# A change to a kernel

A Trainium2 kernel in raw Bass. Each change is traced through the code before it is run; then its result is given, and at the end why.

## The inputs

From the reference program:

~~~python
D_MODEL = 1024
BATCH = 1
SEQ = 512
DEPTH = 1
DEC_BATCH = 8
DEC_SEQ = 8
PAST_LEN = 2048
PAGE_SIZE = 128
NORM_EPS = 1e-6
SSM_D_INNER = 2 * D_MODEL
SSM_HEAD_DIM = 64
SSM_N_HEADS = SSM_D_INNER // SSM_HEAD_DIM
SSM_N_GROUPS = 8
SSM_D_STATE = 128
SSM_CONV_WIDTH = 4
SSM_CONV_DIM = SSM_D_INNER + 2 * SSM_N_GROUPS * SSM_D_STATE
SSM_BC_WIDTH = SSM_N_GROUPS * SSM_D_STATE
SSM_CHUNK = 128
ATTN_HEAD_DIM = 64
ATTN_N_HEADS = D_MODEL // ATTN_HEAD_DIM
ATTN_N_KV_HEADS = 4
ATTN_Q_PER_KV = ATTN_N_HEADS // ATTN_N_KV_HEADS
ATTN_Q_WIDTH = ATTN_N_HEADS * ATTN_HEAD_DIM
ATTN_KV_WIDTH = ATTN_N_KV_HEADS * ATTN_HEAD_DIM
WINDOW = 128
ROPE_THETA = 10000.0
PEER_N_KEYS = 128
PEER_N_EXPERTS = PEER_N_KEYS * PEER_N_KEYS
PEER_HEADS = 8
PEER_QUERY_DIM = 128
PEER_HALF_DIM = PEER_QUERY_DIM // 2
PEER_TOPK = 16
PEER_BLOCK = 128
IN_SPLIT_SIZES = (SSM_D_INNER, SSM_CONV_DIM, SSM_N_HEADS, ATTN_Q_WIDTH, ATTN_KV_WIDTH, ATTN_KV_WIDTH, D_MODEL, D_MODEL)
~~~

The reference program's inputs, by name, type and shape:

~~~text
x_prompt: float32 [1, 512, 1024]
x_sample: float32 [8, 8, 1024]
state_conv: float32 [1, 8, 3, 4096]
state_ssm: float32 [1, 8, 32, 64, 128]
cache_k_window: float32 [1, 8, 128, 4, 64]
cache_v_window: float32 [1, 8, 128, 4, 64]
norm_mix_w: float32 [1, 1024]
w_in: float32 [1, 1024, 9760]
conv_w: float32 [1, 4, 4096]
conv_b: float32 [1, 4096]
dt_bias: float32 [1, 32]
a_log: float32 [1, 32]
d_skip: float32 [1, 32]
ssm_norm_w: float32 [1, 2048]
w_ssm_out: float32 [1, 2048, 1024]
attn_sinks: float32 [1, 16]
w_attn_out: float32 [1, 1024, 1024]
w_out: float32 [1, 1024, 1024]
norm_ffn_w: float32 [1, 1024]
peer_w_q: float32 [1, 1024, 1024]
peer_sub_keys: float32 [1, 2, 128, 64]
peer_u: float32 [1, 16384, 1024]
peer_v: float32 [1, 16384, 1024]
norm_final_w: float32 [1024]
~~~

## The kernel

This version passes the check below. Parts that the changes do not touch are left out, as marked.

~~~python
from contextlib import ExitStack
import concourse.bass as bass
from concourse import mybir
import numpy as np
F32 = mybir.dt.float32
F32R = mybir.dt.float32r
U32 = mybir.dt.uint32
ALU = mybir.AluOpType
ACT = mybir.ActivationFunctionType
AX = mybir.AxisListType
P = 128
D = 1024
KD = D // P
SEQ = 512
SB, SL = 8, 8
NS = SB * SL
T = SEQ + NS
HT = T // 2
CHUNKS = SEQ // P
NC = CHUNKS + 1
INNER = 2 * D
CI = INNER // P
NH, HP, NG = 32, 64, 8
# ... lines 24 to 27 left out
UA = UNITS + SB // 2
GA_AT = UA - 2 * KD
PU = CHUNKS * NG
SU = NC * NG
# ... lines 32 to 39 left out
N_DT = 0
N_XBC = 1
N_Z = N_XBC + CX
N_QKV = N_Z + CI
N_GA = N_QKV + 12
N_ATT = N_GA + KD
N_SSM = N_ATT + KD
# ... lines 47 to 66 left out
P_DT, P_XBC, P_QKV = N_DT, N_XBC, N_Z
P_ATT = P_QKV + 12
P_SSM = P_ATT + KD
P_OUT = P_SSM + 2 * KD
P_PQ = P_OUT + KD
P_SHIFT = N_PQ - P_PQ
# ... lines 73 to 77 left out
class Idx:
    def __init__(self, base, i=0, stride=0):
        self.b, self.i, self.s = base, i, stride
        self.par = base % 2
        if isinstance(i, int):
            base, i, stride = base + i * stride, 0, 0
        self.v = base + i * stride if stride else base
        self.half = base // 2 + i * (stride // 2) if stride else base // 2
        self.first = not stride and base < 2
        self.quart = (self.b - N_V) // 4 + i * (stride // 4)
def plus(n, k):
    return Idx(n.b + k, n.i, n.s)
def slot_of(n):
    return n.b % 2 if n.b < N_V else (2, 3, 1, 0)[(n.b - N_V) % 4]
# ... lines 92 to 110 left out
def at(t, i):
    if isinstance(i, int):
# ... lines 113 to 116 left out
def chunk(c):
    return (c * P, P) if not isinstance(c, int) or c < CHUNKS else (SEQ, NS)
def tokens_of(c):
    return (c * P, P) if c < CHUNKS else (DT, P)
def dram(t, i):
    if isinstance(i, int):
        return t[i]
    return t[bass.ds(i, 1)].rearrange("a p c -> (a p) c")
def dram3(t, i):
    if isinstance(i, int):
        return t[:, i]
    return t[:, bass.ds(i, 1)].rearrange("p a i t -> (p a) i t")
def build(nc, xT, wt, pu, pv, consts, params, subk, conv_in, ropes, amask, smask, s_in, kct, kc, vc,
# ... lines 130 to 136 left out
    with ctx:
# ... lines 138 to 161 left out
        whi = [put(split_r, f"whi{i}", [P, KD, P], F32R) for i in range(2)]
        wlo = [put(split_r, f"wlo{i}", [P, KD, P], F32R) for i in range(2)]
        HH = put(h_r, "h_hi", [P, KD, T], F32R)
        HL = put(h_r, "h_lo", [P, KD, T], F32R)
# ... lines 166 to 217 left out
        S = put(s_r, "state", [P, INNER])
# ... lines 219 to 251 left out
        SC = [put(a_r, f"scores{i}", [P, 4, 2 * WIN]) for i in range(2)]
        AM4 = [put(a_r, f"att_small{i}", [P, 6, 4]) for i in range(2)]
        z_r = over(r2)
        ATT = put(z_r, "att", [P, KD, T])
# ... lines 256 to 292 left out
        whi += [put(e_r, f"whi{i}", [P, KD, P], F32R) for i in (2, 3)]
        wlo += [put(e_r, f"wlo{i}", [P, KD, P], F32R) for i in (2, 3)]
# ... lines 295 to 302 left out
        PS = [ctx.enter_context(nc.psum_tensor(f"ps{i}", [P, 512], F32)) for i in range(8)]
# ... lines 304 to 331 left out
        hi_done, split_ready, tile_done = sem("hi_done"), sem("split_ready"), sem("tile_done")
        slot_used = [sem(f"slot_used{i}") for i in range(2)]
# ... lines 334 to 336 left out
        dve_own = sem("dve_own")
# ... lines 338 to 345 left out
        y_ready, y_used, sd_ready, s_ready = [sem(n) for n in ("y_ready", "y_used", "sd_ready", "s_ready")]
        bms_ready, ubs_ready, off_ready, s0d_ready, cs_ready, cs_used = [
            sem(n) for n in ("bms_ready", "ubs_ready", "off_ready", "s0d_ready", "cs_ready", "cs_used")]
# ... lines 349 to 360 left out
        ga_half, ga_used, sig_ready = [sem(n) for n in ("ga_half", "ga_used", "sig_ready")]
# ... lines 362 to 373 left out
        def _(sp):
            def load(n, src):
                if not n.first:
                    sp.wait_ge(split_ready, n.v - 1)
                sp.dma_start(raw[n.par][:, :], src).then_inc(raw_in[n.par], 16)
# ... lines 379 to 381 left out
            with sp.Fori(1, ahead) as i:
# ... lines 383 to 421 left out
            for v in range(2 * NG):
# ... lines 423 to 425 left out
                sp.wait_ge(cs_used, 2 * v + 2)
# ... lines 427 to 435 left out
            load(Idx(N_QKV + 4), dram(wt, N_QKV + 4))
            load(Idx(N_QKV + 5), dram(wt, N_QKV + 5))
            load(Idx(N_QKV + 6), dram(wt, N_QKV + 6))
            with sp.Fori((N_QKV + 5) // 2 + 1, (N_GA + 3) // 2) as i:
# ... lines 440 to 455 left out
            with sp.Fori((N_GA + 5) // 2, N_V // 2) as i:
# ... lines 457 to 460 left out
            def load_v(n, v):
                sp.dma_start(raw[slot_of(n)][:, :], dram(v_tiles, v)).then_inc(v_in[slot_of(n)], 16)
# ... lines 463 to 467 left out
            for j in range(2, 4):
                sp.wait_ge(split_ready, N_V + j - 3)
                load_v(Idx(N_V + j), j)
            with sp.Fori(1, ET // 4) as i:
                for j in range(4):
                    n = Idx(N_V + j, i, 4)
                    sp.wait_ge(split_ready, n.v - 3)
                    load_v(n, i * 4 + j)
        @block.gpsimd
        def _(pool):
            def low(n):
                slot = slot_of(n)
                pool.wait_ge(hi_done, n.v + 1)
                hi = whi[slot][:, :, :].rearrange("p k c -> p (k c)")
                lo = wlo[slot][:, :, :].rearrange("p k c -> p (k c)")
                pool.tensor_tensor(lo, raw[n.par][:, :], hi.bitcast(F32), ALU.subtract).then_inc(split_ready, 1)
# ... lines 484 to 490 left out
            with pool.Fori(0, (N_Z + 1) // 2) as i:
# ... lines 492 to 527 left out
            low(Idx(N_QKV + 2))
            with pool.Fori((N_QKV + 3) // 2, N_GU // 2) as i:
# ... lines 530 to 547 left out
        def _(pe):
            def project(n, p, xh, xl, k0=0, first=True, last=True, norm=None, l0=0):
                slot = slot_of(n)
                pe.wait_ge(split_ready, n.v + 1)
                if first and not p.first:
                    pe.wait_ge(slot_used[p.par], p.half)
                for k in range(KD):
                    if norm is not None:
                        pe.wait_ge(h_ready, norm * KD + k + 1)
                    for w, x in ((whi, xh), (whi, xl), (wlo, xh)):
                        for h in range(2):
                            mm = pe.matmul(PS[2 * p.par + h][:, 0:HT], w[slot][:, k, :],
                                           x[:, k0 + k + (l0 if x is xl else 0), h * HT:(h + 1) * HT],
                                           start=first and k == 0 and w is whi and x is xh,
                                           stop=last and k == KD - 1 and w is wlo)
                mm.then_inc(tile_done, 1)
            def square_sum(count, buf, start=False, stop=False):
                pe.wait_ge(sq_ready, count + 1)
                for h in range(2):
                    mm = pe.matmul(PS[4 + h][:, 0:HT], ONES[:, :], SQ[buf][:, h * HT:(h + 1) * HT],
# ... lines 568 to 575 left out
            project(Idx(N_DT), Idx(P_DT), HH, HL, norm=0)
            for k in range(2):
                project(Idx(N_XBC + k), Idx(P_XBC + k), HH, HL)
            with pe.Fori(1, CX // 2 - 2) as i:
                for k in range(2):
                    project(Idx(N_XBC + k, i, 2), Idx(P_XBC + k, i, 2), HH, HL)
# ... lines 582 to 588 left out
            for k in range(2):
                project(Idx(N_Z - 4 + k), Idx(P_QKV - 4 + k), HH, HL)
# ... lines 591 to 601 left out
            for k in range(2):
                project(Idx(N_Z - 2 + k), Idx(P_QKV - 2 + k), HH, HL)
# ... lines 604 to 628 left out
            def scores_cb(u):
# ... lines 630 to 633 left out
                if u >= 3:
                    pe.wait_ge(y_used, u - 2)
# ... lines 636 to 659 left out
            def past_part(g, i):
                w, b = divmod(i, SB)
                v, lo = 2 * g + w, 256 + P * w + SL * b
                if i == 0:
                    pe.wait_ge(y_used, PU + g - 2)
# ... lines 665 to 670 left out
            def new_part(g, i):
# ... lines 672 to 676 left out
                if b == 0 and q >= 2:
                    pe.wait_ge(cs_used, q - 1)
# ... lines 679 to 682 left out
            def project_z(m, past=None, new=None):
                n = Idx(N_Z + m)
                slot = slot_of(n)
                pe.wait_ge(split_ready, n.v + 1)
                for h in range(2):
                    if m:
                        pe.wait_ge(zs_ready, 2 * m + h - 1)
                    for k in range(KD):
                        for i, (w, x) in enumerate(((whi, HH), (whi, HL), (wlo, HH))):
                            mm = pe.matmul(PS[2 + h][:, 0:HT], w[slot][:, k, :], x[:, k, h * HT:(h + 1) * HT],
                                           start=k == 0 and i == 0, stop=k == KD - 1 and i == 2)
                        if k == KD - 1:
                            mm.then_inc((z_half, tile_done)[h], 1)
                        if k % 4 == 3:
                            for j in range(8 * h + k - 3, 8 * h + k + 1):
                                if past is not None:
                                    past_part(past, j)
                                if new is not None:
# ... lines 701 to 705 left out
                for r in range(4):
                    h = 4 * g + r
                    out = bank(u)[64 * (r % 2):64 * (r % 2) + 64, P * (r // 2):P * (r // 2) + NS]
                    mm = pe.matmul(out, XDT[0:NS, h * HP:(h + 1) * HP], SEG[u % 2][0:NS, r, 0:NS],
                                   start=True, stop=True)
                mm.then_inc(y_ready, 1)
                if g < NG - 1:
                    project_z(2 * g + 1, past=g + 1)
                    scores_cb(u + 1)
                    project_z(2 * g + 2, new=g)
                else:
                    project_z(2 * g + 1, new=g)
            for k in range(2):
                p = Idx(P_QKV - 2 + k)
                pe.wait_ge(slot_used[p.par], p.half + 1)
            pe.wait_ge(silu_done, CI + 2)
            turn_x(0)
            turn_b(0)
            pe.wait_ge(acum_copied, 1)
            pe.wait_ge(silu_done, CX)
            scores_cb(0)
            turn_x(1)
            turn_b(1)
            for u in range(PU):
                unit(u)
            pe.wait_ge(mt_ready, PU + 1)
            project_z(0, past=0)
            for g in range(NG):
# ... lines 734 to 742 stand in the diff
            for k in (10, 11):
                p = Idx(P_QKV + k)
                pe.wait_ge(slot_used[p.par], p.half + 1)
            pe.wait_ge(rope_done, 10)
            for c in range(NC):
                t0, L = chunk(c)
                for k in range(2):
                    lo = (c % 2) * 2 * P + k * P
                    pe.transpose(PS[4 + c // 2][0:L, lo:lo + P], VT[k][:, t0:t0 + L], ident)
            for k in range(2):
                pe.transpose(PS[7][:, k * P:(k + 1) * P], KP[:, k, SEQ:SEQ + WIN], ident)
                mm = pe.transpose(PS[7][0:NS, (2 + k) * P:(3 + k) * P], KP[:, k, WIN + SEQ:WIN + T], ident)
            mm.then_inc(v_turned, 1)
            def scores_sample(u):
                pe.wait_ge(blk_staged, 1)
                pe.wait_ge(cache_in[u - UNITS], 64)
                for k in range(2):
                    b = 2 * (u - UNITS) + k
                    for g in range(AKV):
                        a, o = 64 * (g % 2), 32 * g
                        lhs = QS[a:a + 64, b, (g // 2) * 32:(g // 2) * 32 + 32]
                        ps = PS[2 * (u % 2) + k][o:o + 32, :]
                        pe.matmul(ps[:, 0:WIN], lhs, KCS[b][a:a + 64, g // 2, :], start=True, stop=True)
                        mm = pe.matmul(ps[:, WIN:WIN + NS], lhs, KP[a:a + 64, g // 2, WIN + SEQ:WIN + T],
                                       start=True, stop=True)
                mm.then_inc(sc_ready, 1)
            def scores(u):
                n, g = divmod(u, AKV)
                if u >= 2:
                    pe.wait_ge(sc_used, u - 1)
                if u >= UNITS:
                    scores_sample(u)
                    return
                a = 64 * (g % 2)
                for r in range(4):
                    lo = (r % 2) * 2 * WIN
                    mm = pe.matmul(PS[2 * (g % 2) + r // 2][:, lo:lo + 2 * WIN],
                                   QT[a:a + 64, (g // 2) * 4 + r, n * P:(n + 1) * P],
                                   KP[a:a + 64, g // 2, n * P:n * P + 2 * WIN], start=True, stop=True)
                mm.then_inc(sc_ready, 1)
# ... lines 783 to 793 left out
                    for r in range(4):
                        mm = pe.transpose(PS[4 + half][:, r * P:(r + 1) * P],
                                          SC[u % 2][:, r, half * WIN:(half + 1) * WIN], ident)
                mm.then_inc(pt_ready, 1)
            def values(u):
                n, g = divmod(u, AKV)
                pe.wait_ge(pt_copied, u + 1)
                if u >= UNITS:
                    v = u - UNITS
                    pe.wait_ge(o_done, UNITS // 2 + v)
                    for k in range(2):
                        for g in range(AKV):
                            a, o, q = 64 * (g % 2), 64 * k + 32 * (g // 2), P * k + 32 * g
                            out = PS[6][a:a + 64, o:o + 32]
                            pe.matmul(out, VCS[2 * v + k][:, g * DH:(g + 1) * DH], PT[:, 0, q:q + 32],
                                      start=True, stop=False)
                            mm = pe.matmul(out, VK[0:NS, NC, g * DH:(g + 1) * DH], PT[0:NS, 1, q:q + 32],
                                           start=False, stop=True)
                    mm.then_inc(pv_ready, 1)
                    return
                if u and g % 2 == 0:
                    pe.wait_ge(o_done, u // 2)
                a = 64 * (g % 2)
                for half in range(2):
                    mm = pe.matmul(PS[6][a:a + 64, :], VK[:, n + half, g * DH:(g + 1) * DH],
                                   PT[:, half, :], start=half == 0, stop=half == 1)
                mm.then_inc(pv_ready, 1)
            def gate_half(u):
                m, h = divmod(u - GA_AT, 2)
# ... lines 823 to 843 stand in the diff
            def group_sums(g, first=False):
                pe.wait_ge(zsq_ready, g * 2 + 2)
                if not first:
                    pe.wait_ge(zstd, g)
                for k in range(2):
                    for h in range(2):
                        mm = pe.matmul(PS[4 + h][:, 0:HT], ONES[:, :], SQZ[k][:, h * HT:(h + 1) * HT],
                                       start=k == 0, stop=k == 1)
                    mm.then_inc(zsq_used, 1)
            group_sums(0, first=True)
            pe.wait_ge(o_done, UNITS // 2 + SB // 2)
            for k in range(2):
                project(Idx(N_ATT + k), Idx(P_ATT + k), OH, OL)
                group_sums(k + 1)
            with pe.Fori(1, KD // 2 - 1) as i:
                for k in range(2):
                    project(Idx(N_ATT + k, i, 2), Idx(P_ATT + k, i, 2), OH, OL)
                    group_sums(i * 2 + (k + 1))
            for k in range(2):
                project(Idx(N_ATT + KD - 2 + k), Idx(P_ATT + KD - 2 + k), OH, OL)
                if k == 0:
                    group_sums(KD - 1)
            with pe.Fori(0, KD // 2) as i:
                for j in range(2):
                    n = [Idx(N_SSM + 3 * j + k, i, 6) for k in range(3)]
                    project(n[0], Idx(P_SSM + 2 * j, i, 4), HH, HL)
                    p = Idx(P_SSM + 2 * j + 1, i, 4)
                    if j == 0:
                        pe.wait_ge(yn_done, NG // 2)
                    project(n[1], p, YHA, YL, last=False)
                    if j == 0:
                        pe.wait_ge(yn_done, NG)
                    project(n[2], p, YHB, YL, first=False, l0=KD)
            pe.wait_ge(merged, KD)
            for k in range(2):
                project(Idx(N_OUT + k), Idx(P_OUT + k), MH, ML)
            square_sum(KD, 0, start=True)
            with pe.Fori(1, KD // 2) as i:
                for k in range(2):
                    project(Idx(N_OUT + k, i, 2), Idx(P_OUT + k, i, 2), MH, ML)
                    square_sum(i * 2 + (KD - 1 + k), 1 - k)
            square_sum(2 * KD - 1, 1, stop=True)
            def key_scores(h, k, p, first=False):
                pe.wait_ge(slot_used[p.par], p.half + 1)
# ... lines 888 to 897 left out
            def single(n):
                p, slot = plus(n, -P_SHIFT), slot_of(n)
                pe.wait_ge(split_ready, n.v + 1)
                pe.wait_ge(slot_used[p.par], p.half)
                for k in range(KD):
                    for w, x in ((whi, HH), (whi, HL), (wlo, HH)):
                        mm = pe.matmul(PS[2 * p.par][:, 0:DT], w[slot][:, k, :], x[:, k, 0:DT],
                                       start=k == 0 and w is whi and x is HH, stop=k == KD - 1 and w is wlo)
                mm.then_inc(tile_done, 1)
            def query(n, norm=None):
                project(n, plus(n, -P_SHIFT), HH, HL, norm=norm)
# ... lines 909 to 915 left out
            with pe.Fori(0, 2) as i:
                for j in range(2):
                    n = Idx(N_PQ + 5 + 3 * j, i, 6)
                    single(n)
                    single(plus(n, 1))
                    key_scores(i * 2 + (2 + j), j, plus(n, -1 - P_SHIFT))
                    query(plus(n, 2))
            for j in range(2):
                n = Idx(N_PQ + 17 + 3 * j)
                single(n)
                single(plus(n, 1))
                key_scores(6 + j, j, plus(n, -1 - P_SHIFT))
                if j == 0:
                    query(plus(n, 2))
# ... lines 930 to 943 left out
            for k in range(KD):
                for x in (HH, HL):
                    mm = pe.matmul(PS[4 + k // 4][:, k % 4 * P:(k % 4 + 1) * P],
                                   x[:, k, DT:T].bitcast(F32), ident, start=x is HH, stop=x is HL)
            mm.then_inc(hs_ready, 1)
            turn_parts(1, first=True)
            with pe.Fori(2, NC) as r:
# ... lines 951 to 965 left out
            def gate_turn(t, n, par, first=False):
                gates(t, first=first)
                for x in range(2 - par):
                    single(plus(n, x))
            for t in range(4):
                gate_turn(t, Idx(N_GU + (0, 2, 3, 5)[t]), t % 2, first=t == 0)
            with pe.Fori(0, BLOCKS // 2) as i:
# ... lines 973 to 975 left out
            with pe.Fori(0, LATE_U // 2) as i:
                for k in range(2):
                    single(Idx(N_LU + k, i, 2))
            def down(n, v, first=False):
                s = slot_of(n)
                b = (n.b - N_V) % 4
                pe.wait_ge(split_ready, n.v + 1)
                pe.wait_ge(act_ready, v + 1)
                order = (1, 3, 4, 5, 6, 7, 2, 0) if first else range(KD)
                for d in order:
                    if first and d in (0, 2):
                        p = Idx(N_V - 1 - P_SHIFT - (d == 2))
                        pe.wait_ge(slot_used[p.par], p.half + 1)
                    for w, x in ((whi, ACH), (whi, ACL), (wlo, ACH)):
                        mm = pe.matmul(PS[d][:, 0:DT], w[s][:, d, :], x[b][:, :],
                                       start=first and w is whi and x is ACH, stop=False)
                mm.then_inc(tile_done, 1)
            for j in range(4):
                down(Idx(N_V + j), j, first=j == 0)
            with pe.Fori(1, ET // 4 - 1) as i:
# ... lines 996 to 998 left out
            def last_block(d):
                for j in range(1, 4):
                    s = slot_of(Idx(N_ALL - 4 + j))
                    for w, x in ((whi, ACH), (whi, ACL), (wlo, ACH)):
                        mm = pe.matmul(PS[d][:, 0:DT], w[s][:, d, :], x[j][:, :], start=False,
                                       stop=j == 3 and w is wlo)
                mm.then_inc(sums_ready, 1)
            pe.wait_ge(split_ready, N_ALL)
# ... lines 1007 to 1025 left out
        def _(act):
            def halves(dst, p, func, **kw):
                for h in range(2):
                    ins = act.activation(dst[:, h * HT:(h + 1) * HT], PS[2 * p.par + h][:, 0:HT], func, **kw)
                return ins
            def norm(turn, src, before=None):
# ... lines 1032 to 1038 left out
                for h in range(2):
                    ins = act.activation(TMP[0][:, h * HT:(h + 1) * HT], PS[4 + h][:, 0:HT], ACT.Sqrt,
# ... lines 1041 to 1050 left out
            def high(n, lag=2):
                slot = slot_of(n)
                if lag:
                    act.wait_ge(tile_done, n.v - lag + 1)
                if n.b < N_V:
                    act.wait_ge(raw_in[n.par], n.half * 16 + 16)
                else:
                    act.wait_ge(v_in[slot], n.quart * 16 + 16)
                act.activation(whi[slot][:, :, :].rearrange("p k c -> p (k c)"), raw[slot][:, :], ACT.Copy)\
# ... lines 1060 to 1066 left out
            for h in range(2):
                ins = act.activation(DV[0:NH, h * HT:(h + 1) * HT], PS[h][0:NH, 0:HT], ACT.Identity,
                                     bias=Q[0:NH, Q_DTB:Q_DTB + 1])
            ins.then_inc(slot_used[0], 1)
# ... lines 1071 to 1073 left out
            def fill(n, m, k, first=False):
                high(plus(n, 2))
                if not first:
                    act.wait_ge(conv_done, m - 1)
                lo, hi = PS[2 * n.par], PS[2 * n.par + 1]
                act.activation(PB[k][:, 3:3 + HT], lo[:, 0:HT], ACT.Copy)
                act.activation(PB[k][:, 3 + HT:3 + SEQ], hi[:, 0:SEQ - HT], ACT.Copy)
                act.activation(SBF[k][:, :, 3:3 + SL],
                               hi[:, SEQ - HT:HT].rearrange("p (b j) -> p b j", b=SB), ACT.Copy)
                if not first:
                    act.wait_ge(silu_done, m - 1)
                for h in range(2):
                    ins = act.activation(CO[k][:, h * HT:(h + 1) * HT], (lo, hi)[h][:, 0:HT], ACT.Identity,
                                         bias=Q[:, bass.ds(m + Q_CB, 1)], scale=Q[:, bass.ds(m * 4 + (Q_CW + 3), 1)])
                ins.then_inc(slot_used[n.par], 1)
# ... lines 1089 to 1091 left out
            def conv_pair(i, tile0, fst, prev):
                for k in range(2):
                    n = Idx(N_XBC + k, i, 2)
                    fill(n, i * 2 + k, k, first=fst)
                    if k == 1 or prev is not None:
# ... lines 1097 to 1099 left out
            with act.Fori(1, CI // 2) as i:
                conv_pair(i, (UX, 0), False, (UX, 0))
            conv_pair(CI // 2, (UB, CI), False, (UX, 0))
            with act.Fori(CI // 2 + 1, CX // 2 - 1) as i:
# ... lines 1104 to 1106 left out
            act.activation(ACT_[:, 0:SEQ], PS[4][0:NH, :], ACT.Copy)
            act.activation(ACT_[:, SEQ:T], PS[5][0:NH, 0:NS], ACT.Copy).then_inc(acum_copied, 1)
# ... lines 1109 to 1141 left out
            def take_b(j):
# ... lines 1143 to 1147 left out
                act.activation(BTK[0:L, 2 * q:2 * q + 2, :],
                               PS[0 if c == CHUNKS else 3][0:L, 0:2 * P].rearrange("p (g n) -> p g n", g=2),
                               ACT.Copy).then_inc(b_taken, 1)
            def z_tile(m):
                if m >= 2:
                    act.wait_ge(yz_ready, m - 1)
                for h in range(2):
                    act.wait_ge((z_half, tile_done)[h], (m, N_Z + m)[h] + 1)
                    act.activation(TMP[m % 2][:, h * HT:(h + 1) * HT], PS[2 + h][:, 0:HT], ACT.Silu)\
# ... lines 1157 to 1162 left out
            for u in range(SU):
# ... lines 1164 to 1167 left out
                if u < SU - 1:
# ... lines 1169 to 1173 left out
                if u >= PU and u < SU - 1:
                    z_tile(2 * (u - PU) + 2)
            act.wait_ge(y_used, SU)
# ... lines 1177 to 1182 left out
            def swap(n, m, k, first=False):
                high(plus(n, 2))
                p = plus(n, P_QKV - N_QKV)
                if not first:
                    act.wait_ge(rope_done, m - 1)
                for h in range(2):
                    for q in range(4):
                        o = 32 * (q ^ 1)
                        ins = act.activation(RS[k][32 * q:32 * q + 32, h * HT:(h + 1) * HT],
                                             PS[2 * p.par + h][o:o + 32, 0:HT], ACT.Copy)
                ins.then_inc(rs_ready, 1)
            for k in range(2):
                swap(Idx(N_QKV + k), k, k, first=True)
            with act.Fori(1, 5) as i:
                for k in range(2):
                    swap(Idx(N_QKV + k, i, 2), i * 2 + k, k)
            for k in range(2):
                n = Idx(N_QKV + 10 + k)
                high(plus(n, 2))
                p = plus(n, P_QKV - N_QKV)
                halves(VT[k], p, ACT.Copy).then_inc(slot_used[p.par], 1)
            def weights(u):
                A = AM4[u % 2]
                act.wait_ge(m_ready, u + 1)
                if u >= UNITS:
                    for k in range(2):
                        act.activation(SC[u % 2][:, k, 0:WIN + NS], SC[u % 2][:, k, 0:WIN + NS], ACT.Exp,
                                       bias=A[:, 2, k:k + 1], scale=DH ** -0.5, accum_out=A[:, 4, k:k + 1])
                    act.activation(A[:, 5, 0:2], A[:, 3, 0:2], ACT.Exp).then_inc(p_exp, 1)
                    return
                for r in range(4):
                    act.activation(SC[u % 2][:, r, :], SC[u % 2][:, r, :], ACT.Exp, bias=A[:, 2, r:r + 1],
                                   scale=DH ** -0.5, accum_out=A[:, 4, r:r + 1])
                act.activation(A[:, 5, :], A[:, 3, :], ACT.Exp).then_inc(p_exp, 1)
            def take(u):
                act.wait_ge(pt_ready, u + 1)
                if u >= 1:
                    act.wait_ge(pv_ready, u)
                if u >= UNITS:
                    act.activation(PT[:, 0, 0:2 * P], PS[4][:, 0:2 * P], ACT.Copy)
                    act.activation(PT[0:NS, 1, 0:2 * P], PS[5][0:NS, 0:2 * P], ACT.Copy).then_inc(pt_copied, 1)
# ... lines 1224 to 1247 stand in the diff
                if sem is not None:
                    act.wait_ge(sem, value)
                halves(TMP[buf], p, ACT.Sigmoid).then_inc(slot_used[p.par], 1)
                for k in range(1, tiles):
                    high(plus(n, 2 + k))
            def z_square(g, k, first=False):
                if not first:
                    act.wait_ge(zsq_used, g * 2 + (k - 1))
                act.activation(SQZ[k][:, :], at(UX, g * 2 + k), ACT.Square).then_inc(zsq_ready, 1)
            def z_std(g, first=False):
                act.wait_ge(zsq_used, g * 2 + 2)
                if not first:
                    act.wait_ge(y_scaled, g)
                for h in range(2):
                    ins = act.activation(RINV[:, h * HT:(h + 1) * HT], PS[4 + h][:, 0:HT], ACT.Sqrt,
                                         bias=Q[:, Q_EPS:Q_EPS + 1], scale=float(NG) / INNER)
                ins.then_inc(zstd, 1)
            act.wait_ge(stored, 16 * (6 + 2 * SB))
            act.wait_ge(yz_ready, CI)
            act.wait_ge(pv_ready, UA)
            for h in range(2):
# ... lines 1269 to 1297 stand in the diff
                for k in range(2):
                    gate(Idx(N_SSM + 3 * k, i, 6), Idx(P_SSM + 2 * k, i, 4), k, 3, merged, i * 2 + (k - 1))
            act.wait_ge(tile_done, N_OUT)
            for b, (k0, k1) in enumerate(((0, 2), (2, KD))):
                act.dma_start(X[:, k0:k1, :], xT.rearrange("p (k t) -> p k t", k=KD)[:, k0:k1, :])\
                    .then_inc(x_again[b], 16)
            norm(1, X, lambda k: (high(Idx(N_OUT + 2 + k)),
                                  act.wait_ge(slot_used[Idx(P_OUT + k).par], Idx(P_OUT + k).half + 1)))
            def queries(n, h, k, first=False):
                high(plus(n, 2))
                if not first:
                    act.wait_ge(score_ready, h - 1)
                halves(QP[k], plus(n, -P_SHIFT), ACT.Copy).then_inc(slot_used[n.par], 1)
            def early(n, u):
                p, k = plus(n, -P_SHIFT), u.par
                high(plus(n, 2))
                if not u.first:
                    act.wait_ge(act_out[k], u.half * 16)
                act.activation(TMP[k][:, 0:DT], PS[2 * p.par][:, 0:DT], ACT.Gelu).then_inc(slot_used[p.par], 1)
                act.wait_ge(slot_used[p.par], p.half + 1)
                act.dma_start(dram(act_dram, u.v), TMP[k][:, 0:DT]).then_inc(act_out[k], 16)
            def take_scores(h, k, first=False):
                act.wait_ge(score_ready, h + 1)
                if not first:
                    act.wait_ge(head_done, h - 1)
                for j in range(2):
                    act.activation(SCO[k][:, 0:CHUNKS, j, :],
                                   PS[4 + j][:, :].rearrange("p (c n) -> p c n", c=CHUNKS), ACT.Copy)
                    ins = act.activation(SCO[k][:, CHUNKS, j, :], PS[6 + j][:, 0:P], ACT.Copy)
# ... lines 1327 to 1335 left out
            with act.Fori(0, 2) as i:
                for j in range(2):
                    n = Idx(N_PQ + 5 + 3 * j, i, 6)
                    for k in range(2):
                        early(plus(n, k), Idx(2 + 2 * j + k, i, 4))
                    take_scores(i * 2 + (2 + j), j)
                    queries(plus(n, 2), i * 2 + (3 + j), 1 - j)
            for j in range(2):
                n = Idx(N_PQ + 17 + 3 * j)
                for k in range(2):
                    early(plus(n, k), Idx(10 + 2 * j + k))
                take_scores(6 + j, j)
                if j == 0:
                    queries(plus(n, 2), 7, 1)
# ... lines 1350 to 1359 left out
            act.activation(HS[:, 0:D // 2], PS[4][:, :], ACT.Copy)
            act.activation(HS[:, D // 2:D], PS[5][:, :], ACT.Copy).then_inc(hs_done, 1)
            gate_exp(1)
            with act.Fori(2, NC) as r:
# ... lines 1364 to 1378 left out
            def g_block(b, buf, first, base, stride, i, last=False):
                if not first:
                    act.wait_ge(g_out[buf], (b - buf) * 8)
                for t in range(4):
                    for k in range(QUADS):
                        act.wait_ge(g_ready, b * 16 + (4 * t + k + 1))
                        out = GB[buf][:, :, 16 * t + 4 * k:16 * t + 4 * k + 4]
                        act.activation(out, PS[4 + k][:, :].rearrange("p (i t) -> p i t", t=4), ACT.Copy)\
                            .then_inc(g_copied, 1)
                        if not last or t < 3:
# ... lines 1389 to 1396 left out
            with act.Fori(0, BLOCKS // 2 - 1) as i:
                g_block(i * 2 + 1, 1, False, BLOCK_U, 2 * BLOCK_U, i)
                g_block(i * 2 + 2, 0, False, 2 * BLOCK_U, 2 * BLOCK_U, i)
            for b in (BLOCKS - 2, BLOCKS - 1):
                g_block(b, b % 2, False, b * BLOCK_U, 0, 0, last=b == BLOCKS - 1)
# ... lines 1402 to 1406 left out
            with act.Fori(0, LATE_U // 2 - 1) as i:
# ... lines 1408 to 1422 left out
            with act.Fori(0, ET // 4 - 1) as i:
# ... lines 1424 to 1427 left out
            def weigh(k):
                act.activation(YO[:, k, :], X[:, k, :], ACT.Copy, scale=Q[:, Q_FIN + k:Q_FIN + k + 1])\
# ... lines 1430 to 1455 left out
        def _(dve):
            own = Chain(dve, dve_own)
            def halves(p, dst, src, op):
                for h in range(2):
                    cut = slice(h * HT, (h + 1) * HT)
                    ins = dve.tensor_tensor(dst[:, cut], PS[2 * p.par + h][:, 0:HT], src[:, cut], op)
# ... lines 1462 to 1467 left out
            def norm_h(turn, src, w0):
                dve.wait_ge(std_ready, turn + 1)
                own.link(dve.reciprocal(RINV[:, :], TMP[0][:, :]))
                for k in range(KD):
                    own.link(dve.scalar_tensor_tensor(TMP[k % 2][:, :], src[:, k, :], Q[:, w0 + k:w0 + k + 1],
                                                      RINV[:, :], ALU.mult, ALU.mult))
                    split(HH[:, k, :], HL[:, k, :], TMP[k % 2][:, :]).then_inc(h_ready, 1)
# ... lines 1475 to 1479 left out
            dve.wait_ge(slot_used[0], 1)
# ... lines 1481 to 1495 left out
            def conv(i, k, first=False):
                m = i * 2 + k
                n = Idx(N_XBC + k, i, 2)
                dve.wait_ge(slot_used[n.par], n.half + 1)
# ... lines 1500 to 1506 left out
                own.mark(dve.tensor_copy(SBF[k][:, :, 0:3], CIN[:, m] if isinstance(m, int) else
                                         CIN[:, bass.ds(m, 1), :, :].rearrange("p a b j -> p (a b) j")))
                for tap in range(3):
# ... lines 1510 to 1512 left out
                    if tap == 2:
                        own.mark(dve.tensor_copy(at(COP, m), PB[k][:, SEQ:SEQ + 3]))
                        dst = COS_[:, m] if isinstance(m, int) else \
# ... lines 1516 to 1524 left out
            with dve.Fori(1, CX // 2 - 2) as i:
# ... lines 1526 to 1555 left out
            def prep(j):
# ... lines 1557 to 1562 left out
                for dst, w in ((XDT, DTK), (XDD, DTE)):
                    ins = dve.tensor_tensor(dst[0:L, q * 512:(q + 1) * 512].rearrange("p (h d) -> p h d", d=HP), x,
                                            bc(w[0:L, c, q * 8:(q + 1) * 8], HP), ALU.mult)
                    if w is DTK:
# ... lines 1567 to 1597 left out
            def back(u):
# ... lines 1599 to 1609 left out
                dve.nop(nofuse=True).then_inc(y_used, 1)
            def add_states(g, w):
                v = 2 * g + w
                dve.wait_ge(s0d_ready, v + 1)
                for half in range(2):
                    dve.wait_ge(cs_ready, 2 * v + half + 1)
                    part = S0[v % 8][:, 4 * half:4 * half + 4, :]
                    dve.tensor_tensor(part, part,
                                      PS[(7, 1)[half]][:, :].rearrange("p (b c) -> p b c", b=4),
                                      ALU.add).then_inc(cs_used, 1)
            def back_sample(g):
# ... lines 1621 to 1625 left out
                dve.tensor_tensor(e, e, PS[4 + u % 3][:, 256:512].rearrange("p (w t) -> p w t", w=2)[:, :, 0:NS],
                                  ALU.mult).then_inc(y_used, 1)
                own.wait()
                dve.wait_ge(y_used, u + 1)
# ... lines 1630 to 1661 left out
            def rope(p, m, k, dst, first=False):
                dve.wait_ge(rs_ready, m + 1)
                halves(p, RT[k], CS[:, 0, :], ALU.mult).then_inc(slot_used[p.par], 1)
                own.mark(dve.tensor_tensor(RS[k][:, :], RS[k][:, :], CS[:, 1, :], ALU.mult))
                own.wait()
                dve.wait_ge(slot_used[p.par], p.half + 1)
                dve.tensor_tensor(dst, RT[k][:, :], RS[k][:, :], ALU.add).then_inc(rope_done, 1)
            dve.wait_ge(rope_in, 16)
            for k in range(2):
                rope(Idx(P_QKV + k), k, k, QT[:, k, :])
            with dve.Fori(1, 4) as i:
                own.enter(i, 1, 4)
                for k in range(2):
                    rope(Idx(P_QKV + k, i, 2), i * 2 + k, k, at(QT, i * 2 + k))
                own.leave(3)
            for k in range(2):
                rope(Idx(P_QKV + 8 + k), 8 + k, k, KP[:, k, WIN:WIN + T])
# ... lines 1679 to 1735 left out
            def take_sample(u):
                v = u - UNITS
                dve.wait_ge(pv_ready, u + 1)
                cut = slice(SEQ + 2 * SL * v, SEQ + 2 * SL * (v + 1))
                o = PS[6][:, 0:2 * KD * SL].rearrange("p (k m j) -> p m k j", k=2, m=KD)
                hi = OH[:, :, cut].rearrange("p m (k j) -> p m k j", k=2)
                own.link(dve.tensor_copy(hi, o))
                dve.tensor_tensor(OL[:, :, cut].rearrange("p m (k j) -> p m k j", k=2), o, hi.bitcast(F32),
# ... lines 1744 to 1760 left out
                if u > UNITS:
                    take_sample(u - 1)
                if u < UA - 2:
                    front(u + 2)
            take_sample(UA - 1)
            def att(n, p, m, buf):
                dve.wait_ge(tile_done, n.v + 1)
                dve.wait_ge(sig_ready, m + 1)
                halves(p, at(ATT, m), TMP[buf], ALU.mult).then_inc(slot_used[p.par], 1)
            def yn(g, yh):
                dve.wait_ge(zstd, g + 1)
                own.link(dve.reciprocal(RINV[:, :], RINV[:, :]))
                for k in range(2):
                    y = at(UX, g * 2 + k)
                    m = g * 2 + k
                    ins = dve.scalar_tensor_tensor(y, y, Q[:, bass.ds(m + Q_SNW, 1)],
                                                   RINV[:, :], ALU.mult, ALU.mult)
                    if k == 0:
                        own.mark(ins)
                ins.then_inc(y_scaled, 1)
                own.wait()
                dve.wait_ge(y_scaled, g + 1)
                for k in range(2):
                    y, hi = at(UX, g * 2 + k), yh(k)
                    own.link(dve.tensor_copy(hi, y))
                    ins = dve.tensor_tensor(at(YL, g * 2 + k), y, hi.bitcast(F32), ALU.subtract)
                    if k == 0:
                        own.mark(ins)
                ins.then_inc(yn_done, 1)
# ... lines 1790 to 1800 stand in the diff
                with dve.Fori(first, last) as i:
                    own.enter(i, first, 12)
                    att_pair(i, half)
                    own.leave(last - first)
            def merge(i, k):
                n, p, g = Idx(N_SSM + 3 * k + 2, i, 6), Idx(P_SSM + 2 * k + 1, i, 4), Idx(P_SSM + 2 * k, i, 4)
                m = i * 2 + k
                dve.wait_ge(tile_done, n.v + 1)
                dve.wait_ge(slot_used[g.par], g.half + 1)
                halves(p, TMP[k], TMP[k], ALU.mult).then_inc(slot_used[p.par], 1)
                own.wait()
                dve.wait_ge(slot_used[p.par], p.half + 1)
                own.link(dve.tensor_tensor(TMP[k][:, :], TMP[k][:, :], at(ATT, m), ALU.add))
                dve.nop(nofuse=True)
                split(at(MH, m), at(ML, m), TMP[k][:, :]).then_inc(merged, 1)
            with dve.Fori(0, KD // 2) as i:
                own.enter(i, 0, 6)
                for k in range(2):
                    merge(i, k)
                own.leave(KD // 2)
            def residual(i, k):
                n, p = Idx(N_OUT + k, i, 2), Idx(P_OUT + k, i, 2)
                dve.wait_ge(tile_done, n.v + 1)
                x = at(X, i * 2 + k)
                halves(p, x, x, ALU.add).then_inc(slot_used[p.par], 1)
            dve.wait_ge(x_again[0], 16)
            for k in range(2):
                residual(0, k)
            dve.wait_ge(x_again[1], 16)
            with dve.Fori(1, KD // 2) as i:
# ... lines 1831 to 1835 left out
            for k in range(2):
                p = Idx(P_OUT + KD - 2 + k)
                dve.wait_ge(slot_used[p.par], p.half + 1)
            norm_h(1, X, Q_FFN)
            def head(i, k):
# ... lines 1841 to 1862 left out
                for dst, src in ((TV, TVH), (TI, TIH)):
                    out = dst[:, :, bass.ds(h, 1), :, :].rearrange("p c a j k -> p c (a j k)")
                    ins = dve.tensor_copy(out, src[:, :, :, :].rearrange("p c j k -> p c (j k)"))
                    if dst is TV:
# ... lines 1867 to 1870 left out
            with dve.Fori(0, PH // 2) as i:
# ... lines 1872 to 1885 left out
            def route(c):
                L = P
                for dst, src in ((TVC, TV), (TIC, TI)):
                    s = src[0:L, c, :, :, :] if isinstance(c, int) else \
# ... lines 1890 to 1915 left out
                if not isinstance(c, int) or 0 < c < CHUNKS:
# ... lines 1917 to 1934 left out
                dve.wait_ge(gexp, 1 if isinstance(c, int) and c == CHUNKS else c + 2)
# ... lines 1936 to 1947 left out
            with dve.Fori(1, CHUNKS) as c:
# ... lines 1949 to 1967 left out
            def row_dot(s, b, landed):
                row = GR[b]
                dve.wait_ge(row_in[b], landed * 16 + 16)
                dot = DOT[:, s:s + 1] if isinstance(s, int) else DOT[:, bass.ds(s, 1)]
# ... lines 1972 to 1980 left out
            with dve.Fori(0, BLOCKS // 2) as i:
# ... lines 1982 to 1985 left out
            def low(n):
                slot = slot_of(n)
                dve.wait_ge(hi_done, n.v + 1)
                hi = whi[slot][:, :, :].rearrange("p k c -> p (k c)")
                lo = wlo[slot][:, :, :].rearrange("p k c -> p (k c)")
                dve.tensor_tensor(lo, raw[slot][:, :], hi.bitcast(F32), ALU.subtract).then_inc(split_ready, 1)
            def row_add(s, b, landed):
                dve.wait_ge(row_in[b], landed * 16 + 16 * (ROWS // RING + 1))
                own.wait()
                w = RW[:, s:s + 1] if isinstance(s, int) else RW[:, bass.ds(s, 1)]
# ... lines 1996 to 1998 left out
            def acts(b, v, n, first=False):
                dve.wait_ge(gated_in[b], n.quart * 32 + 32)
                own.link(dve.tensor_tensor(GE[b][:, :], GE[b][:, :], G2[b][:, :], ALU.mult))
                if not first:
                    dve.wait_ge(tile_done, n.v - 3)
                split(ACH[b][:, :], ACL[b][:, :], GE[b][:, :]).then_inc(act_ready, 1)
            dve.wait_ge(split_ready, N_LU)
# ... lines 2006 to 2020 left out
            with dve.Fori(1, ET // 4) as i:
# ... lines 2022 to 2109 left out
    half = DH // 2
# ... lines 2111 to 2172 left out
~~~

## The check

Each version is built for the chip and then run in the instruction-level simulator with its race detector on. The run must end, and the outputs must be finite and agree with the reference within bounds. A version can fail by a data race, a semaphore race, a deadlock, NaN or inf, wrong values, a read of memory that it has not written, or a refusal by the build. The simulator fills memory that was never written with NaN and refuses most reads of bytes that still belong to an earlier tile.

## Change 1, to the kernel above

~~~diff
--- before.py
+++ after.py
@@ -734,9 +734,19 @@
                 unit_sample(g)
             pe.wait_ge(zs_ready, 2 * CI)
             project(Idx(N_QKV), Idx(P_QKV), HH, HL)
-            pe.wait_ge(cs_used, 4 * NG)
-            pe.wait_ge(y_used, SU)
-            project(Idx(N_QKV + 1), Idx(P_QKV + 1), HH, HL)
+            n, p = Idx(N_QKV + 1), Idx(P_QKV + 1)
+            slot = slot_of(n)
+            pe.wait_ge(split_ready, n.v + 1)
+            pe.wait_ge(slot_used[p.par], p.half)
+            for h in range(2):
+                if h:
+                    pe.wait_ge(cs_used, 4 * NG)
+                    pe.wait_ge(y_used, SU)
+                for k in range(KD):
+                    for w, x in ((whi, HH), (whi, HL), (wlo, HH)):
+                        mm = pe.matmul(PS[2 * p.par + h][:, 0:HT], w[slot][:, k, :], x[:, k, h * HT:(h + 1) * HT],
+                                       start=k == 0 and w is whi and x is HH, stop=k == KD - 1 and w is wlo)
+            mm.then_inc(tile_done, 1)
             with pe.Fori(1, 6) as i:
                 for k in range(2):
                     project(Idx(N_QKV + k, i, 2), Idx(P_QKV + k, i, 2), HH, HL)
@@ -823,21 +833,24 @@
                 n = Idx(N_GA + m)
                 slot = slot_of(n)
                 pe.wait_ge(split_ready, n.v + 1)
-                if u > GA_AT:
+                if m:
                     pe.wait_ge(ga_used, u - GA_AT)
                 for k in range(KD):
                     for w, x in ((whi, HH), (whi, HL), (wlo, HH)):
-                        mm = pe.matmul(PS[7][:, 0:HT], w[slot][:, k, :], x[:, k, h * HT:(h + 1) * HT],
+                        mm = pe.matmul(PS[6 if u == GA_AT else 7][:, 0:HT], w[slot][:, k, :], x[:, k, h * HT:(h + 1) * HT],
                                        start=k == 0 and w is whi and x is HH, stop=k == KD - 1 and w is wlo)
                 mm.then_inc((ga_half, tile_done)[h], 1)
+            gate_half(GA_AT)
             pe.wait_ge(v_tok, 1)
             for u in range(2):
                 scores(u)
+            gate_half(GA_AT + 1)
+            pe.wait_ge(ga_used, 1)
             for u in range(UA):
                 turn(u)
                 if u < UA - 2:
                     scores(u + 2)
-                if u >= GA_AT:
+                if u >= GA_AT + 2:
                     gate_half(u)
                 values(u)
             pe.wait_ge(sc_used, UA)
@@ -1224,24 +1237,26 @@
                     return
                 act.activation(PT[:, 0, :], PS[4][:, :], ACT.Copy)
                 act.activation(PT[:, 1, :], PS[5][:, :], ACT.Copy).then_inc(pt_copied, 1)
-            for u in range(2):
-                weights(u)
             def store_gate(u):
                 m, h = divmod(u - GA_AT, 2)
                 act.wait_ge((ga_half, tile_done)[h], (m, N_GA + m)[h] + 1)
                 if m:
                     act.wait_ge(ga_out[h], 16 * m)
                 cut = RINV[:, h * HT:(h + 1) * HT]
-                act.activation(cut, PS[7][:, 0:HT], ACT.Copy).then_inc(ga_used, 1)
+                act.activation(cut, PS[6 if u == GA_AT else 7][:, 0:HT], ACT.Copy).then_inc(ga_used, 1)
                 act.wait_ge(ga_used, u - GA_AT + 1)
                 act.dma_start(ga_dram[m, :, h * HT:(h + 1) * HT], cut).then_inc(ga_out[h], 16)
                 if h:
                     high(Idx(N_GA + m + 2))
+            store_gate(GA_AT)
+            for u in range(2):
+                weights(u)
+            store_gate(GA_AT + 1)
             for u in range(UA):
                 take(u)
                 if u < UA - 2:
                     weights(u + 2)
-                if u >= GA_AT:
+                if u >= GA_AT + 2:
                     store_gate(u)
             def gate(n, p, buf, tiles, sem=None, value=None):
                 high(plus(n, 2))
@@ -1269,29 +1284,32 @@
                 act.wait_ge(ga_out[h], 16 * KD)
             def gate_back(m, k):
                 act.dma_start(TMP[k][:, :], dram(ga_dram, m)).then_inc(ga_back[k], 16)
-            def att_gate(n, p, i, k, last=False):
+            def att_gate(n, p, i, k, first=False, last=False):
                 m = i * 2 + k
+                z_std(m, first=first and k == 0)
+                if not (last and k):
+                    for j in range(2):
+                        z_square(m + 1, j)
+                    if not (first and k == 0):
+                        p = plus(p, -1)
+                        act.wait_ge(slot_used[p.par], p.half + 1)
+                    gate_back(m + 1, 1 - k)
                 act.wait_ge(ga_back[k], i * 16 + 16)
                 act.activation(TMP[k][:, :], TMP[k][:, :], ACT.Sigmoid).then_inc(sig_ready, 1)
                 high(plus(n, 2))
-                z_std(m, first=isinstance(m, int) and m == 0)
-                if not (last and k):
-                    for j in range(2):
-                        z_square(m + 1, j)
+            gate_back(0, 0)
+            for k in range(2):
+                z_square(0, k, first=True)
+            for k in range(2):
+                att_gate(Idx(N_ATT + k), Idx(P_ATT + k), 0, k, first=True)
+            with act.Fori(1, KD // 2 - 1) as i:
+                for k in range(2):
+                    att_gate(Idx(N_ATT + k, i, 2), Idx(P_ATT + k, i, 2), i, k)
+            for k in range(2):
+                att_gate(Idx(N_ATT + KD - 2 + k), Idx(P_ATT + KD - 2 + k), KD // 2 - 1, k, last=True)
+            for k in range(2):
+                p = Idx(P_ATT + KD - 2 + k)
                 act.wait_ge(slot_used[p.par], p.half + 1)
-                if not last:
-                    gate_back(m + 2, k)
-            for k in range(2):
-                gate_back(k, k)
-            for k in range(2):
-                z_square(0, k, first=True)
-            for k in range(2):
-                att_gate(Idx(N_ATT + k), Idx(P_ATT + k), 0, k)
-            with act.Fori(1, KD // 2 - 1) as i:
-                for k in range(2):
-                    att_gate(Idx(N_ATT + k, i, 2), Idx(P_ATT + k, i, 2), i, k)
-            for k in range(2):
-                att_gate(Idx(N_ATT + KD - 2 + k), Idx(P_ATT + KD - 2 + k), KD // 2 - 1, k, last=True)
             for k in range(2):
                 gate(Idx(N_SSM + 3 * k), Idx(P_SSM + 2 * k), k, 3)
             with act.Fori(1, KD // 2) as i:
@@ -1790,11 +1808,11 @@
             def att_pair(i, half):
                 for k in range(2):
                     m = i * 2 + k
-                    att(Idx(N_ATT + k, i, 2), Idx(P_ATT + k, i, 2), m, k)
                     if half:
                         yn(m, lambda j: at(YHB, (i * 2 + (k - KD // 2)) * 2 + j))
                     else:
                         yn(m, lambda j: at(YHA, m * 2 + j))
+                    att(Idx(N_ATT + k, i, 2), Idx(P_ATT + k, i, 2), m, k)
             dve.wait_ge(o_done, UNITS // 2 + SB // 2)
             for half in range(2):
                 first, last = KD // 4 * half, KD // 4 * (half + 1)
~~~

### Trace

1. Hunks in order.
 - PE, `N_QKV + 1`: the inlined projection writes half 0 before `cs_used >= 4 * NG` and `y_used >= SU`, and half 1 after them. It touches the banks `PS[2 * p.par + h]` and `tile_done`.
 - PE, `gate_half`: the first half (u = GA_AT) goes to `PS[6]` instead of `PS[7]` and is issued before `pe.wait_ge(v_tok, 1)`. The second is issued after `scores(0)` and `scores(1)`. A wait `ga_used >= 1` is added, and the loop takes u >= GA_AT + 2.
 - ACT, `store_gate`: reads `PS[6]` for the first half; the first two calls move around `weights(0)` and `weights(1)`. It touches RINV, ga_dram, `ga_used`, `ga_out`.
 - ACT, `att_gate`: z_std and z_square come first, and gate_back is one tile ahead with the other TMP buffer. Two slot_used waits come at the end.
 - DVE, `att_pair`: `yn` goes before `att`.

2. Numbers. T = 576, HT = 288, KD = 8, CI = 16. N_Z = 33 (CX = 32), N_QKV = 49, N_GA = 61, N_ATT = 69, N_SSM = 77. P_QKV = 33, P_ATT = 45. Attention has AKV = 4 groups over 4 chunks, so UNITS = 16, UA = 20, GA_AT = 4. The gate halves are u = 4..19, which gives m = 0..7 and h = 0, 1.

3. Inlined projection of n = 50. p = 34, par 0, half 17, so half 0 goes to `PS[0]` and half 1 to `PS[1]`. `add_states` reads `PS[(7, 1)[half]]`, so `cs_used` protects banks 7 and 1; bank 1 is still written after the wait. `y_used` in `back_sample` is for `PS[4 + u % 3]`. The printed reader of `PS[0]` is `take_b` for c == CHUNKS, the BTK copy that signals `b_taken`. Whether PE waited for that before, and whether `unit` uses bank 0, lies in lines left out. Nothing printed shows a fault here. There is one `tile_done` increment, as before.

4. First gate half on PE. What does `PS[6]` hold when `gate_half(4)` is issued? Just above, the V transposes run `for c in range(NC)` with output `PS[4 + c // 2][0:L, lo:lo + P]`. At c = 0, 1 the bank is 4; at c = 2, 3 it is 5; at c = 4 it is `PS[6]` with t0 = 512, L = 64 and lo = 0 for k = 0, 128 for k = 1. So the sample tokens' V occupies `PS[6][0:64, 0:256]`. It is wanted: `values` later reads `VK[0:NS, NC, ...]`, so some engine has to evacuate that block into VK. The last transpose into `PS[7]` carries `mm.then_inc(v_turned, 1)`.

5. The next PE instructions are those of `gate_half(4)`, since only function definitions stand between. m = 0, h = 0, n = 61. Its waits are `split_ready >= 62`, and `if m:` is false, so there is no wait on ga_used. Then matmuls write `PS[6][:, 0:288]`, first with start=True. `pe.wait_ge(v_tok, 1)` comes after it.

6. Does `split_ready >= 62` imply that the V block has been read? Pool's `low(61)` needs `hi_done >= 62`, which ACT's `high(61)` gives. That call is `high(plus(n, 2))` with n = N_QKV + 10 = 59, waiting `tile_done >= 60`. It stands before `halves(VT[k], ...)` on ACT for k = 0. PE's transposes wait for those VT copies through `slot_used`. So `split_ready = 62` can hold before `v_turned` is even raised; it says nothing about what comes after the transposes.

7. Who reads the block? ACT's instructions after the VT copies are printed: definitions of weights and take, then `store_gate(4)`, with no read of banks 4 to 6 for VK. The Trainium skill's PSUM page says that GpSimd and DMA cannot touch PSUM. That leaves DVE, whose lines 1679 to 1735 are left out. Whatever its exact form, the copy has to follow the last transpose of chunk 4, and those transposes' printed increment is `v_turned`, the same PE point after which `gate_half(4)` may start at once. The answer back to PE is `v_tok`, and PE reaches that wait only after 24 matmuls into bank 6. The DVE read and the PE write of `PS[6][0:64, 0:256]` are unordered. By the same PSUM page, two engines in one bank and quadrant at once is also a collision.

8. Could `ga_used` or ACT's part help? `store_gate(4)` waits `ga_half >= 1`, which comes after the matmuls. It orders only the later reuse of the bank. No.

9. Rest of the gate halves. `gate_half(5)` writes `PS[7]` after v_tok, so the K transposes' bank is covered by the same wait as before. `ga_used >= 1` stands before the loop, so `values(0)` writes `PS[6]` only after ACT has taken the half. u = 6 waits `ga_used >= 2`; u = 19 waits 15. On ACT, `store_gate(5)` waits `tile_done >= 62`, and its `high(63)` with lag 2 wants 62 too. PE does `gate_half(5)` without needing weights(0), so there is no cycle. u = 6 has `ga_out[0] >= 16`, raised by the first store.

10. `att_gate`. m = 0: z_std(0), z_square(1, 0 and 1), gate_back(1, 1), wait `ga_back[0] >= 16`, sigmoid to TMP[0]. DVE: yn(0) waits `zstd >= 1`, then att(0) waits `sig_ready >= 1`. m = 1: z_std waits `y_scaled >= 1` from yn(0). z_square(2, 0) waits `zsq_used >= 3`, from group_sums(1), whose `zsq_ready >= 4` was met at m = 0. Then p = 45, par 1, waits `slot_used[1] >= 23`, raised by att(0), so TMP[0] is free for gate_back(2, 0).

11. Middle trip i = 2, k = 0: `plus(p, -1)` has base 44 and stride 2, so value 48, par 0, half 24. That is tile m = 3's p = 45 + 3 = 48, correct. The last, m = 7, skips the block, and the two closing waits cover TMP for `gate`. No cycle: yn before att on DVE matches z_std before sigmoid on ACT.

12. Weighing. The att reordering and the gate counters close. The bank 0 early start cannot be settled from the printed lines. The decisive item is the first gate half in `PS[6]`, over the transposed sample V, with the `v_tok` wait placed after it. On every schedule no semaphore orders that write with the evacuation, so the forecast is that the race detector reports a PSUM access conflict between PE and the V copy; wrong V values would only be a consequence.

Verdict before the run: it fails with a data race (chance of passing: 5 in 100).

### Result

The version failed with a data race.

~~~text
PsumBankConflict: PSUM bank conflict (core 0): DVE READ(ps6) and the earlier PE WRITE(ps6) both use PSUM bank 6, partitions 0-31, and nothing orders them: the earlier instruction is PE instruction #3702 and engine DVE is only synchronized with PE instructions through #3688.
Prior Instruction I-4550 :  PE Matmult out=[dt.float32@ps6_set:[[512, 128], [1, 288]]] in=[dt.float32r@h_lo_56_set+2304:[[4608, 128], [1, 288]], dt.float32r@whi1_52_set+512:[[1024, 128], [1, 128]]] start_tensor_calc=False stop_tensor_calc=False tile_size=(128, 128) tile_position=(0, 0) 
Current Instruction I-15021 : DVE TensorCopy out=[dt.float32@v_tok_127_set+1280:[[1536, 64], [1, 256]]] in=[dt.float32@ps6_set:[[512, 64], [1, 256]]]  update:S[dve_own]++1
~~~

## Trying a fix

Step 7 found this fault: the PE write is `gate_half(GA_AT)` into columns 0 to 287 of `ps6`, and the DVE read is the 64-by-256 sample V copy. The repair must put `pe.wait_ge(v_tok, 1)` ahead of that half, because `v_tok` is likely DVE's answer for the evacuation.

~~~diff
--- before.py
+++ after.py
@@ -841,6 +841,6 @@
                                        start=k == 0 and w is whi and x is HH, stop=k == KD - 1 and w is wlo)
                 mm.then_inc((ga_half, tile_done)[h], 1)
+            pe.wait_ge(v_tok, 1)
             gate_half(GA_AT)
-            pe.wait_ge(v_tok, 1)
             for u in range(2):
                 scores(u)
~~~

The passing kernel let `values(0)` reuse `PS[6]` with `v_tok` as the visible cover, so the wait likely covers the copy. The first half stays ahead of the scores, and no new cycle appears, since the V copy does not need the gate. The risk is `gate_half(GA_AT + 1)`: `v_tok` may not cover every read of `PS[7]`. Earlier reuse of RINV and bank 0 also rests on left-out lines. These weigh less than the cure. Chance of passing: 82 in 100.

The patched version passed the check.

The run reports no conflict in bank 6 or bank 7. It bears out the cause's guess that `v_tok`, whose increment stands in lines left out, follows the V copy, though the patched version was not run on a chip. The patch cures the fault. It gives up the first half's overlap with that copy. So the wait did not have to go ahead of that half: by the printed lines `PS[3]`, in PE's matmul and ACT's read, would keep the overlap, with `ga_used >= 1` before `scores(1)`, since PE has already waited for ACT's VT copies out of that bank.

## Why change 1 failed

The message and the Trainium skill's PSUM page give the rule: two engines that use one bank and quadrant of PSUM must be ordered. Before the change every gate half was issued after `v_tok`, and into bank 7. A chip would be harmed: the matmuls can overwrite V before it is copied, or collide with the read and raise `PSUM_COLLISION`.

The trace in hindsight. The forecast before the run of change 1 was right, by the right cause. Steps 4 to 7 decided it, and they hold. Step 7 inferred the DVE copy from left-out lines, and the message confirms it. Step 3 left the early start in bank 0 open; the patched version keeps that start, as well as the `att_gate` and `att_pair` reordering of steps 10 and 11, and the check accepts them together, though no run tested any of them alone.

To carry over. When a matmul is hoisted above a semaphore wait and given another PSUM bank, list what that bank still holds at the new place and check that its evacuation is ordered before the write, not only that the bank's next user waits.
